# A change to a kernel

A Trainium2 kernel in raw Bass. Each change is traced through the code before it is run; then its result is given, and at the end why.

## The inputs

From the reference program:

~~~python
D_MODEL = 1024
BATCH = 1
SEQ = 512
DEPTH = 2
N_MIXERS = 2
SB_HEADS = 16
SB_HEAD_DIM = D_MODEL // SB_HEADS
Q_BLOCK = 128
D_RNN = (D_MODEL * 5) // 4
LRU_BLOCKS = 10
LRU_BLOCK_W = D_RNN // LRU_BLOCKS
CONV_W = 4
LRU_C = 8.0
D_FF = ((8 * D_MODEL // 3 + 127) // 128) * 128
N_SUB = 3
MACARON_W = 0.5
EPS = 1e-6
N_SB_LAYERS = (DEPTH + 1) // 2
N_LRU_LAYERS = DEPTH // 2
HEAD_DIM = 64
ROPE_THETA = 10000.0
RMS_EPS = 1e-6
N_BRANCH = 3
A_HEADS = 6
A_WIDTH = A_HEADS * HEAD_DIM
A_BLOCK = 256
A_TOPK = 3
A_QCHUNK = 32
B_HEADS = 6
B_WIDTH = B_HEADS * HEAD_DIM
B_KV_DIM = HEAD_DIM
B_TOPK = 256
B_IDX_HEADS = 4
B_IDX_DIM = HEAD_DIM
B_QCHUNK = 128
C_GROUPS = ((128, 1), (512, 4), (2048, 16))
C_SLOTS = 4
C_HEADS = C_SLOTS * len(C_GROUPS)
C_WIDTH = C_SLOTS * HEAD_DIM
C_BLOCK = 128
IN_WIDTH = sum(IN_SPLITS)
IN_OFFSETS = tuple(int(o) for o in np.cumsum(IN_SPLITS)[:-1])
_drawn_inputs = setup_inputs
def setup_inputs(seed=0):
    out = dict(first_inputs(seed))
    for name, value in second_inputs(seed + 1).items():
        if name != "x":
            out[name + "_2"] = value
    return out
def setup_inputs(seed=0):
    import zlib
    import numpy as np
    out = dict(_drawn_inputs(seed))
    spreads = {}
    factors = {'lru_b_r': 5.628, 'norm_g_2': 5.272, 'final_norm_g_2': 2.808}
    for name, (base, spread) in spreads.items():
        noise = np.random.default_rng([zlib.crc32(name.encode()), seed]).standard_normal(out[name].shape)
        drawn = base * np.exp(spread * noise) if base else spread * noise
        out[name] = jnp.asarray(drawn.astype(out[name].dtype))
    for name, factor in factors.items():
        out[name] = (out[name] * factor).astype(out[name].dtype)
    return out
~~~

## The kernel

This version passes the check below. Parts that the changes do not touch are left out, as marked.

~~~python
from contextlib import ExitStack
import numpy as np
import concourse.bass as bass
from concourse import mybir
F32 = mybir.dt.float32
F32R = mybir.dt.float32r
ALU = mybir.AluOpType
ACT = mybir.ActivationFunctionType
AX = mybir.AxisListType
P = 128
MASKED = -1.0e30
NOT_CAUSAL = -3.0e38
PICKED = -3.4e38
PICKED_BELOW = -3.2e38
ENGINES = ("PE", "ACT", "DVE", "POOL")
COMBOS = ((0, 0), (0, 1), (1, 0))
# ... lines 17 to 21 left out
        self.engine, self.steps, self.count, self.passed, self.newest = engine, steps, {}, {}, (None, 0)
    def up(self, sem, *step, by=1):
        n = self.count[id(sem)] = self.count.get(id(sem), 0) + by
        self.newest = (sem, n)
        if step:
            self.steps[step] = (sem, n)
        return sem, by
    def mark(self, *step):
        self.steps[step] = self.newest
    def wait_ge(self, sem, value):
        if value > self.passed.get(id(sem), 0):
            self.passed[id(sem)] = value
            self.engine.wait_ge(sem, value)
def build(nc, t, out):
    S, D = t["x"].shape[1:]
    KD = D // P
    NT = S // P
    FF = t["ffn_w_down"].shape[2]
    RNN = t["lru_w_out"].shape[1]
    NB = RNN // P
    HD = 64
    PANEL = 2 * P
# ... lines 44 to 50 left out
    HALF = (slice(0, S // 2), slice(S // 2, S))
    with ExitStack() as ctx:
        def sb(name, shape, dt=F32):
            return ctx.enter_context(nc.sbuf_tensor(name, shape, dt))
        def sem(name):
            return ctx.enter_context(nc.semaphore(name))
# ... lines 57 to 59 left out
        H = (sb("h_high", [P, KD, S], F32R), sb("h_low", [P, KD, S], F32R))
        with nc.sbuf_tensor("y_plain", [P, 2, KD, S], F32) as y_plain:
            pass
        Y = (sb("y_high", [P, KD, S], F32R), sb("y_low", [P, KD, S], F32R))
# ... lines 64 to 70 left out
        ident = sb("ident", [P, P])
# ... lines 72 to 74 left out
        rope_c = sb("rope_c", [P, S])
        rope_s = sb("rope_s", [P, S])
# ... lines 77 to 88 left out
        psum = ctx.enter_context(nc.psum_tensor("psum", [P, 8, 512], F32))
        flat = psum[:, :, :].rearrange("p b c -> p (b c)")
        s_product, s_turn, s_attend, s_sums = (sem(n) for n in ("product_summed", "transposed", "attention_summed", "column_sums"))
        s_high, s_taken, s_square, s_act = (sem(n) for n in ("w_high_cast", "psum_taken", "normed_act", "activated"))
        s_low, s_gemv, s_norm, s_vec = (sem(n) for n in ("w_low_left", "mod_summed", "normed_dve", "vector_done"))
# ... lines 94 to 99 stand in the diff
        steps, base_of = {}, {}
        counting = [True]
        def at(*step):
            return steps.get(step, (None, 0)) if counting[0] else steps[step]
        def fence(q, name):
            for engine in ENGINES:
                q.wait_ge(*at("past", name, engine))
        def tiles(first, *shape):
# ... lines 108 to 136 left out
        EARLY = NB - KD
# ... lines 138 to 151 left out
        def piece(src, k, first=0):
# ... lines 153 to 155 left out
        def panel(stage, what, pieces, low="DVE"):
# ... lines 157 to 162 left out
        def back_panels(stage, row0, w, nk, last=True):
# ... lines 164 to 167 left out
        def ffn_panels(stage):
            layer, which = FFN[stage]
            w = t["ffn_w_gu"][layer, which]
            for row, nk in ROWS_OF_FF:
                for c0 in range(row, row + nk, 2):
                    parts = [((name, c0), [piece(w[:, part + c0 * P:part + c0 * P + PANEL], KD)]) for part, name in ((0, "gate"), (FF, "up"))]
# ... lines 174 to 179 left out
        def plan():
# ... lines 181 to 194 left out
            for n0 in range(0, NB, 2):
                parts = [((name, n0), [piece(w[:, part + n0 * P:part + n0 * P + PANEL], KD)]) for part, name in ((0, "gate"), (RNN, "x"))]
                parts = parts if n0 == 0 else parts[::-1]
# ... lines 198 to 260 left out
        AFTER = {"f0": "sb", "sb": "f1", "f1": "f2", "f2": "lru", "lru": "f3", "f3": "h0", "h0": "h1", "h1": "end2"}
# ... lines 262 to 274 left out
        MOD_OF = {"f0": (0, 0, 0.5), "sb": (0, 1, 1.0), "f1": (0, 2, 0.5), "f2": (1, 0, 0.5), "lru": (1, 1, 1.0), "f3": (1, 2, 0.5)}
        def gain_of(name, j):
            return {"end1": lambda: v("final_norm_g", j), "h0": lambda: v("norm_g_2", j), "h1": lambda: v("norm_g_2", KD + j)}.get(name, lambda: gain_in[:, j:j + 1])()
        def shift_of(name, j):
            if name not in MOD_OF:
                return None
            layer, sub, _ = MOD_OF[name]
# ... lines 282 to 307 left out
        def hybrid_views(layer):
# ... lines 309 to 314 left out
            def spare(i, j0, j1):
                return y_plain[:, i, j0:j1, :]
# ... lines 317 to 342 left out
            def turn(name, c0, m):
# ... lines 344 to 361 left out
            for p in range(-1, len(L.pairs)):
                for w in range(2):
                    for item in L.beside[p][w]:
                        L.bank_of[item] = 6 + len(L.bank_of) % 2
            kinds = {"b_g": "gate", "c_g": "gate", "m_g": "merge", "c_v": "turned"}
            L.what = lambda name, c0: "tokens" if (name, c0) == ("c_v", 0) else kinds.get(name, "rope")
            def last_tile(name, c0):
                return 0 if (name, c0) == ("b_g", 256) else 1
            def begun(p, w):
                return [(name, c0) for how, name, c0, m in L.beside[p][w] if how == "product" and m == 0]
            def done(p, w):
# ... lines 373 to 379 stand in the diff
                       ("a_q", 256): [L.aq[:, 2, :], L.ak[:, 0, :]], ("a_k", 128): [L.ak[:, 1, :], L.ak[:, 2, :]],
                       ("b_q", 0): [L.bq[0][:, 0, :], L.bq[1][:, 0, :]], ("b_q", 256): [L.bq[2][:, 0, :], L.bk[:, 0, :]]}
            for g in range(3):
                for name, dst in (("c_q", L.cq[g]), ("c_k", L.ck[g])):
                    L.dests[name, 256 * g] = [dst[:, 0, :], dst[:, 1, :]]
            L.gates = {("b_g", 0): L.bg[:, 0:2, :], ("b_g", 256): L.bg[:, 2:3, :], ("c_g", 0): L.cg, ("a_g", 128): L.ag[:, 1:3, :]}
            def parts(name, c0):
                return {("i_k", 0): (HD,), ("b_q", 256): (P, HD)}.get((name, c0), (P, P))
            def dilation(name, c0):
                return (1, 4, 16)[c0 // PANEL] if name in ("c_q", "c_k") else 1
# ... lines 390 to 394 left out
            def rows(p):
# ... lines 396 to 405 left out
            def width(p):
# ... lines 407 to 414 left out
            order = [("i_q", 0), ("i_k", 0), ("a_q", 0), ("a_q", 256), ("a_k", 128), ("a_v", 256), ("c_q", 0), ("c_k", 0),
                     ("c_q", 256), ("c_k", 256), ("c_v", 256), ("b_q", 0), ("b_q", 256), ("c_q", 512), ("c_k", 512), ("c_v", 512)]
            rotated = [u for u in order if u in L.dests]
            stage = f"h{layer}"
            def x_left(name, c0):
                if name == "a_v":
                    return [("av_turned", stage)]
                if name == "c_v":
                    return [("cv_turned", stage, c0)]
                more = [("bv_turned", stage)] if (name, c0) == ("b_q", 256) else []
                return more + [("swapped", stage, name, c0)] + [("rope_cos", stage, name, c0, m) for m in range(len(L.dests[name, c0]))]
            def y_left(name, c0):
                return [("roped", stage, name, c0, len(L.dests[name, c0]) - 1)]
            def x_free(name, c0):
                at_ = order.index((name, c0))
                return x_left(*order[at_ - 1]) if at_ else []
# ... lines 431 to 440 stand in the diff
            L.k_of = lambda kind, h: (L.ak[(h % 2) * HD:(h % 2) * HD + HD, h // 2, :] if kind == "A" else L.bk[(h % 2) * HD:(h % 2) * HD + HD, 0, :])
            L.v_of = lambda kind, h, kt: L.av[:, kt, h * HD:(h + 1) * HD] if kind == "A" else L.bv[:, kt, :]
            return L
# ... lines 444 to 447 left out
        def tensor(q):
# ... lines 449 to 453 left out
            def take_pair():
                b = only[0]
                if b is None:
                    b = 2 * (turn_of[0] % 4)
                    turn_of[0] += 1
                for bank in (b, b + 1):
                    wait_free(bank)
                return b
            def wait_free(bank):
                for step in free[bank]:
                    q.wait_ge(*at(*step))
            def free_pair(b, *done):
                free[b] = free[b + 1] = list(done)
            def turn():
# ... lines 468 to 472 left out
                last = mod_panels.index((layer, sub, part, KD // 2 - 1))
                q.wait_ge(*at("mod_sum", last))
# ... lines 475 to 493 left out
            def product(key, X, x_ready, ks, n, widths=(P, P)):
# ... lines 495 to 499 left out
                for at_k, k in enumerate(ks):
# ... lines 501 to 504 left out
                    for m, width in enumerate(widths):
                        for a, b in COMBOS:
                            mm = e.matmul(psum[0:width, base + m, :], wv[a][:, at_k, c0:c0 + width], X[b][:, k, :],
# ... lines 508 to 512 left out
            def product_tiles(key, X, x_ready, ks):
# ... lines 514 to 518 left out
                for m in range(2):
                    wait_free(base + m)
                    for at_k, k in enumerate(ks):
# ... lines 522 to 524 left out
                        for a, b in COMBOS:
                            mm = e.matmul(psum[:, base + m, :], wv[a][:, at_k, m * P:(m + 1) * P], X[b][:, k, :],
# ... lines 527 to 530 left out
            def product_tokens(key, X, x_ready, n):
# ... lines 532 to 536 left out
                for tt in range(NT):
                    for k in range(KD):
# ... lines 539 to 542 left out
                        for a, b in COMBOS:
                            o = (base + tt // 2) * 512 + (tt % 2) * PANEL
                            mm = e.matmul(flat[:, o:o + n], X[b][:, k, tt * P:(tt + 1) * P], wv[a][:, k, :],
# ... lines 546 to 587 left out
            def first_products(stage):
                for h in range(2):
                    for p, what in enumerate(FIRST[stage]):
# ... lines 591 to 600 left out
                        for at_ in range(2 * KD):
# ... lines 602 to 604 left out
                            for a, b in COMBOS:
                                first, last = (a, b) == COMBOS[0] and k == 0, (a, b) == COMBOS[-1] and k == KD - 1
# ... lines 607 to 705 left out
                def beside(part, u):
                    key = (stage, part, u)
                    if part == 2:
                        free_pair(product_tokens(key, H, hr, PANEL), ("qkv", part, u))
                        return
                    b = product_tiles(key, H, hr, range(KD))
                    for m in range(2):
                        free[b + m] = [("qkv_tile", part, u, m)]
# ... lines 714 to 833 left out
            def hybrid(layer):
# ... lines 835 to 988 left out
                def panel_tile(name, c0, m):
                    key, bank = (stage, name, c0), L.bank_of["product", name, c0, m]
# ... lines 991 to 996 left out
                    wait_free(bank)
                    tokens = L.what(name, c0) == "tokens"
                    for tt in (2 * m, 2 * m + 1) if tokens else (0,):
                        for k in range(KD):
# ... lines 1001 to 1003 left out
                            for a, b in COMBOS:
                                first, last = k == 0 and (a, b) == COMBOS[0], k == KD - 1 and (a, b) == COMBOS[-1]
                                if tokens:
                                    mm = e.matmul(psum[:, bank, (tt % 2) * PANEL:(tt % 2 + 1) * PANEL], H[b][:, k, tt * P:(tt + 1) * P], wv[a][:, k, :],
                                                  start=first, stop=last)
                                else:
                                    mm = e.matmul(psum[:, bank, :], wv[a][:, k, m * P:(m + 1) * P], H[b][:, k, :], start=first, stop=last)
                    mm.then_inc(*q.up(s_product, "product_tile", *key, m))
                    if m == L.last_tile(name, c0):
                        q.mark("w_done", i)
                    free[bank] = [("evicted", stage, "product", name, c0, m)]
                def tile_turned(name, c0, m):
                    bank = L.bank_of["turn", name, c0, m]
                    wait_free(bank)
# ... lines 1018 to 1027 stand in the diff
                        if how == "turn":
                            tile_turned(name, c0, m)
                        else:
                            panel_tile(name, c0, m)
                def lse_turns():
                    for x in range(2):
                        q.wait_ge(*at("scores_taken", stage, n_pairs - 1, x))
# ... lines 1035 to 1052 left out
                for bank in (2, 3):
                    free[bank] = [("turned_taken", stage, n_pairs - 1, x) for x in range(2)]
                for g in range(3):
                    free[L.lse_bank[g]] = [("lse", stage, g)]
                free[OUT] = [("out_taken", stage, n_pairs - 1)]
                only[0] = None
                q.mark("past", (stage, "heads"), "PE")
# ... lines 1060 to 1075 stand in the diff
                        for b in range(3):
                            o = b * D + jj * PANEL
                            base = columns("m_g", o)
                            free_pair(base, ("merge_gate", stage, "m_g", o))
# ... lines 1080 to 1086 left out
                    for b, (k0, k1) in enumerate(MERGED):
                        base = base_of["branch", stage, jj, b] = take_pair()
                        for m in range(2):
                            for k in range(k0, k1):
                                q.wait_ge(*at("y_high", stage, k))
                                q.wait_ge(*at("y_low", stage, k))
                                for x, y in COMBOS:
                                    mm = e.matmul(psum[:, base + m, :], wv[x][:, k, m * P:(m + 1) * P], Y[y][:, k, :],
                                                  start=(k == k0 and (x, y) == (0, 0)), stop=(k == k1 - 1 and (x, y) == COMBOS[-1]))
                        mm.then_inc(*q.up(s_product, "branch", stage, jj, b))
# ... lines 1097 to 1135 left out
        def scalar(q):
            e = q.engine
            stream = [0]
            def split_to(i):
                for m, kind, x in entries_to(stream, i):
                    if kind == "w":
                        key, pieces, _ = panels[x]
# ... lines 1143 to 1157 left out
            def squares(name, c, h=None):
                if h is None:
                    fence(q, ("norm", name))
                    dst, where = n_acc, slice(0, S)
# ... lines 1162 to 1164 left out
                else:
                    i, dst = square_of(c, h)
# ... lines 1167 to 1406 left out
            def hybrid(layer):
                stage = f"h{layer}"
                L = hybrid_views(layer)
                def rope_copy(name, c0):
                    for step in L.x_free(name, c0):
                        q.wait_ge(*at(*step))
                    parts, n = L.parts(name, c0), len(L.dests[name, c0])
# ... lines 1414 to 1446 left out
                e.copy(L.rope_x[:, 0, :], taken_product(key)[:, 0, :]).then_inc(*q.up(s_taken, "av_columns", stage))
# ... lines 1448 to 1476 left out
                def evict(how, name, c0, m):
                    what, last = L.what(name, c0), m == L.last_tile(name, c0)
                    src = psum[:, L.bank_of[how, name, c0, m], :]
                    step = ("evicted", stage, how, name, c0, m)
                    if how == "turn":
                        q.wait_ge(*at("tile_turned", stage, name, c0, m))
                        if name == "b_q":
                            e.copy(L.bv, src[:, 0:NT * HD].rearrange("p (n c) -> p n c", n=NT)).then_inc(*q.up(s_taken, *step))
                            q.mark("bv", stage)
                            return
                        g = c0 // PANEL
                        if g == 2:
                            q.wait_ge(*at("head_out", stage, 4))
                        e.copy(L.cv[g][:, :, m * P:(m + 1) * P], src.rearrange("p (n c) -> p n c", n=NT)).then_inc(*q.up(s_taken, *step))
                        if m:
                            q.mark("cv", stage, g)
# ... lines 1493 to 1506 stand in the diff
                        e.activation(L.gates[name, c0][:, m, :], src, ACT.Silu).then_inc(*q.up(s_taken, *step))
                        if name == "b_g":
                            e.preload_act_table_set("natural_log_exp_and_others")
                        if last:
                            q.mark("gate", stage, name, c0)
                    if what == "tokens":
                        q.wait_ge(*at("head_out", stage, 2))
                        e.copy(L.cv[0][:, 2 * m:2 * m + 2, :], src.rearrange("p (t c) -> p t c", c=PANEL)).then_inc(*q.up(s_taken, *step))
                        if last:
                            q.mark("cv", stage, 0)
                    if what == "merge":
                        for before in L.sg_free(c0 // D, 0):
                            q.wait_ge(*at(*before))
# ... lines 1520 to 1523 left out
                def finish(p):
# ... lines 1525 to 1529 left out
                    dil = (1, 4, 16)[g]
                    dst, src = L.og[g][ti], psum[:, 5, :]
                    if dil > 1:
                        dst, src = dst.rearrange("p (j r) -> p r j", r=dil), src.rearrange("p (r j) -> p r j", r=dil)
                    q.wait_ge(*at("head_out", stage, p))
                    e.copy(dst, src).then_inc(*q.up(s_act, "out_taken", stage, p))
                q.mark("past", (stage, "heads_begin"), "ACT")
                def lse_rows():
                    q.wait_ge(*at("head_out", stage, n_pairs - 2))
                    for g, dil in enumerate((1, 4, 16)):
                        src, dst = psum[0:4, L.lse_bank[g], :], L.lse_rows[g]
                        if dil > 1:
                            src, dst = src.rearrange("p (r j) -> p r j", r=dil), dst.rearrange("p (j r) -> p r j", r=dil)
# ... lines 1543 to 1567 stand in the diff
                    if p == n_pairs - 1:
                        for g in range(3):
                            q.wait_ge(*at("mix_exponent", stage, g))
                            e.activation(L.lse_rows[g], L.lse_rows[g], ACT.Exp).then_inc(*q.up(s_act, "mix_exp", stage, g))
                    cast(p, 1)
                q.mark("past", (stage, "heads"), "ACT")
# ... lines 1574 to 1604 left out
            e.copy(vec[:, KD:n_vec], psum[:, base_of.get("vec", 0), 0:n_vec - KD]).then_inc(*q.up(s_act, "vec"))
# ... lines 1606 to 1620 left out
        def vector(q):
# ... lines 1622 to 1635 left out
            def turn():
# ... lines 1637 to 2020 left out
            def hybrid(layer):
# ... lines 2022 to 2024 left out
                def rope_rest(name, c0, *after):
                    dil, parts = L.dilation(name, c0), L.parts(name, c0)
                    for m, dst in enumerate(L.dests[name, c0]):
                        p = parts[m]
                        src, cos, sin, to = L.rope_x[0:p, m, :], rope_c[0:p, :], L.rope_y[0:p, m, :], dst[0:p, :]
                        if dil > 1:
                            src, cos, sin = (a.rearrange("p (j r) -> p j r", r=dil) for a in (src, cos, sin))
                            to = to.rearrange("p (r j) -> p j r", r=dil)
                        q.wait_ge(*at("swapped", stage, name, c0))
                        q.wait_ge(*at("rope_tables"))
                        if m:
                            for step in after:
                                q.wait_ge(*at(*step))
                            e.tensor_tensor(to, src, cos, ALU.mult).then_inc(*q.up(s_vec, "rope_cos", stage, name, c0, m))
                        e.tensor_tensor(L.rope_y[0:p, m, :], L.rope_y[0:p, m, :], rope_s[0:p, :], ALU.mult).then_inc(*q.up(s_vec))
                        q.wait_ge(*q.newest)
                        q.wait_ge(*at("rope_cos", stage, name, c0, m))
                        e.tensor_tensor(to, to, sin, ALU.add).then_inc(*q.up(s_vec, "roped", stage, name, c0, m))
# ... lines 2043 to 2063 left out
                def some(k):
                    for n in rounds[:k]:
                        row, m8 = L.score[:, ROW_AT[n]:ROW_AT[n] + P * (n + 1)], L.best[:, 8 * n:8 * n + 8]
                        q.wait_ge(*at("index_masked", stage))
                        q.wait_ge(*picked.get(n, (None, 0)))
# ... lines 2069 to 2083 left out
                rope_rest("a_q", 256)
                take((stage, "a_k", 128))
                some(5)
                rope_rest("a_k", 128)
                take((stage, "a_v", 256))
                some(6)
                take((stage, "a_g", 128))
# ... lines 2091 to 2096 stand in the diff
                        return causal[:, :], ("causal_made",)
                    if kind == "B":
                        return L.score, ("selected", stage)
                    return L.masks[g], ("mask", stage, g)
                def take_scores(p, x):
                    kind, ti, g = L.pairs[p]
                    buf, width, o = L.SS[2 * (p % 2) + x], L.width(p), L.score_at(p, x)
                    mask, made = mask_of(p)
                    fence(q, (stage, "heads_begin"))
                    q.wait_ge(*at("scores", stage, p))
                    q.wait_ge(*at(*made))
# ... lines 2108 to 2112 left out
                    m.then_inc(*q.up(s_vec, "scores_taken", stage, p, x))
                def row_max(p, x):
                    buf, m0 = L.SS[2 * (p % 2) + x], 16 * (2 * (p % 2) + x)
                    q.wait_ge(*at("scores_taken", stage, p, x))
# ... lines 2117 to 2134 left out
                def lse_add(p, x):
                    kind, ti, g = L.pairs[p]
                    m0 = 16 * (2 * (p % 2) + x)
                    if kind == "C":
                        sums = L.lse[g][:, :, 2 * ti + x]
                        q.wait_ge(*at("log_sum", stage, p, x))
                        e.tensor_tensor(sums, sums, L.stat[:, m0:m0 + 4], ALU.add).then_inc(*q.up(s_vec, "lse_added", stage, p, x))
# ... lines 2142 to 2152 stand in the diff
                        q.wait_ge(*at("lse", stage, g))
                    e.tensor_tensor(mix, rows[0], rows[1], ALU.max).then_inc(*q.up(s_vec))
                    q.wait_ge(*q.newest)
                    e.tensor_tensor(mix, mix, rows[2], ALU.max).then_inc(*q.up(s_vec))
                    q.wait_ge(*q.newest)
                    for g in range(3):
                        e.tensor_tensor(rows[g], rows[g], mix, ALU.subtract).then_inc(*q.up(s_vec, "mix_exponent", stage, g))
                    for g in range(3):
                        q.wait_ge(*at("mix_exp", stage, g))
                    e.tensor_tensor(mix, rows[0], rows[1], ALU.add).then_inc(*q.up(s_vec))
                    q.wait_ge(*q.newest)
                    e.tensor_tensor(mix, mix, rows[2], ALU.add).then_inc(*q.up(s_vec))
                    q.wait_ge(*q.newest)
                    e.reciprocal(mix, mix).then_inc(*q.up(s_vec))
# ... lines 2167 to 2169 left out
                    m.then_inc(*q.up(s_vec, "mix_weights", stage))
# ... lines 2171 to 2185 left out
                for p in range(-1, n_pairs + 1):
                    if p + 1 < n_pairs:
                        for x in range(2):
                            take_scores(p + 1, x)
                    if p >= 1:
                        gate_out(p - 1)
# ... lines 2192 to 2198 stand in the diff
                    if p + 1 < n_pairs:
                        for x in range(2):
                            weights(p + 1, x)
# ... lines 2202 to 2208 stand in the diff
                        for x in range(2):
                            lse_add(p + 1, x)
                    if p == n_pairs - 1:
                        mix_weights()
                q.mark("past", (stage, "heads"), "DVE")
# ... lines 2214 to 2223 stand in the diff
                    q.wait_ge(*q.newest)
                    q.wait_ge(*at("gate", stage, "c_g", 0))
                    e.tensor_tensor(L.cg[:, m, :], L.cg[:, m, :], L.og[0][m], ALU.mult).then_inc(*q.up(s_vec, "mixed_gated", stage, m))
                    split_low(stage, 6 + m, 6 + m, L.cg[:, m, :])
                q.mark("past", (stage, "mixed"), "DVE")
# ... lines 2229 to 2232 left out
                for jj in range(KD // 2):
# ... lines 2234 to 2237 left out
                    dst = L.merged[:, 2 * jj:2 * jj + 2, :]
# ... lines 2239 to 2241 left out
                    for b in range(3):
                        base = base_of.get(("branch", stage, jj, b), 0)
                        q.wait_ge(*at("branch", stage, jj, b))
                        q.wait_ge(*at("merge_gate", stage, "m_g", b * D + jj * PANEL))
                        e.tensor_tensor(L.sg[b], L.sg[b], psum[:, base:base + 2, :], ALU.mult).then_inc(*q.up(s_vec, "merged_part", stage, jj, b))
                        q.wait_ge(*q.newest)
                        if b == 1:
                            fence(q, (stage, "mixed"))
                            e.tensor_tensor(dst, L.sg[0], L.sg[1], ALU.add).then_inc(*q.up(s_vec))
                        if b == 2:
                            e.tensor_tensor(dst, dst, L.sg[2], ALU.add).then_inc(*q.up(s_vec, "merged", stage, jj))
# ... lines 2253 to 2276 left out
        def gpsimd(q):
# ... lines 2278 to 2334 left out
            def rglru():
                stage = "lru"
                def second(n0):
# ... lines 2338 to 2348 left out
            def hybrid(layer):
                stage = f"h{layer}"
                L = hybrid_views(layer)
                def rope_cos(name, c0, *after):
                    dil, p = L.dilation(name, c0), L.parts(name, c0)[0]
                    src, cos, to = L.rope_x[0:p, 0, :], rope_c[0:p, :], L.dests[name, c0][0][0:p, :]
                    if dil > 1:
                        src, cos = (a.rearrange("p (j r) -> p j r", r=dil) for a in (src, cos))
                        to = to.rearrange("p (r j) -> p j r", r=dil)
                    q.wait_ge(*at("roped_in", stage, name, c0))
                    q.wait_ge(*at("swapped", stage, name, c0))
                    q.wait_ge(*at("rope_tables"))
                    for step in after:
                        q.wait_ge(*at(*step))
                    e.tensor_tensor(to, src, cos, ALU.mult).then_inc(*q.up(s_pool, "rope_cos", stage, name, c0, 0))
# ... lines 2364 to 2375 left out
                m.then_inc(*q.up(s_pool, "index_masked", stage))
# ... lines 2377 to 2384 left out
                def groups_rows():
                    sel = L.sel[0:4, :, :]
                    q.wait_ge(*at("head_out", stage, len(L.pairs) - 2))
                    e.memset(sel, 1.0).then_inc(*q.up(s_pool))
                    q.wait_ge(*q.newest)
                    e.affine_select(out=sel, in_=sel, pattern=[[P, 2], [1, P]], compare_op=ALU.is_ge, fill=0.0, base=0, channel_multiplier=-HD).then_inc(
                        *q.up(s_pool))
                    q.wait_ge(*q.newest)
                    e.affine_select(out=sel, in_=sel, pattern=[[-P, 2], [-1, P]], compare_op=ALU.is_gt, fill=0.0, base=HD, channel_multiplier=HD).then_inc(
                        *q.up(s_pool, "mix_sel", stage))
                def dilated_mask(g):
                    mk = L.masks[g]
                    if g == 2:
                        for x in range(2):
                            q.wait_ge(*at("scores_taken", stage, 4, x))
                    e.memset(mk, 0.0).then_inc(*q.up(s_pool))
                    q.wait_ge(*q.newest)
                    if g == 0:
# ... lines 2403 to 2405 left out
                        m.then_inc(*q.up(s_pool, "mask", stage, g))
                        return
                    m = e.affine_select(out=mk, in_=mk, pattern=[[0, 4], [-1, P]], compare_op=ALU.is_ge, fill=MASKED, base=0, channel_multiplier=1)
                    if g == 1:
                        m.then_inc(*q.up(s_pool, "mask", stage, g))
                        return
                    m.then_inc(*q.up(s_pool))
                    n_sub = S // 16
                    for u in range(1, P // n_sub):
                        blk = mk.rearrange("p (n c) -> p n c", n=4)[:, :, (u - 1) * n_sub:u * n_sub]
# ... lines 2416 to 2426 stand in the diff
                    for w, (a, b) in L.spans(p):
# ... lines 2428 to 2437 stand in the diff
                        groups_rows()
                q.mark("past", (stage, "heads"), "POOL")
                take((stage, "m_g", 2 * D))
                q.mark("past", (stage, "mixed"), "POOL")
                for jj in range(KD // 2):
                    if jj:
                        for b in range(3):
                            take((stage, "m_g", b * D + jj * PANEL))
# ... lines 2446 to 2452 left out
            e.affine_select(out=ident[:, :], in_=ones[:, :], pattern=[[1, P]], compare_op=ALU.is_equal, fill=0.0, base=0, channel_multiplier=-1).then_inc(
# ... lines 2454 to 2467 left out
        def sync(q):
# ... lines 2469 to 2474 left out
            def load_entry(m):
# ... lines 2476 to 2479 left out
                for first, n, k, src in pieces:
                    e.dma_start(raw[raw_at[m]][:, first:first + n].rearrange("p (k n) -> p k n", k=k), src).then_inc(
                        *q.up(s_raw[raw_at[m]], "landed", m, by=16))
            def split_to(i):
                last = raw_of["w", min(i + 2, len(panels) - 1)]
# ... lines 2485 to 2512 left out
            def rglru():
# ... lines 2514 to 2516 left out
                e.dma_start(lru_wr, t["lru_w_r"][0].rearrange("n k j -> k n j")).then_inc(*q.up(s_gate_w, by=16))
                e.dma_start(lru_wi, t["lru_w_i"][0].rearrange("n k j -> k n j")).then_inc(*q.up(s_gate_w, "gate_w", by=16))
# ... lines 2519 to 2523 left out
            def hybrid(layer):
                stage = f"h{layer}"
                L = hybrid_views(layer)
                def swap(name, c0):
                    parts, n = L.parts(name, c0), len(L.dests[name, c0])
                    q.wait_ge(*at("roped_in", stage, name, c0))
                    for step in L.y_free(name, c0):
                        q.wait_ge(*at(*step))
                    for r in range(0, parts[0], HD):
                        m = sum(1 for p in parts[:n] if p > r)
                        for a, b in ((r, r + 32), (r + 32, r)):
                            e.dma_start(L.rope_y[a:a + 32, 0:m, :], L.rope_x[b:b + 32, 0:m, :]).then_inc(*q.up(s_swap, "swapped", stage, name, c0, by=16))
                def copy_half(which, dst, *after):
                    for step in after:
                        q.wait_ge(*at(*step))
                    e.dma_start(dst[HD:P, :, :], dst[0:HD, :, :]).then_inc(*q.up(s_dup, "copied_half", stage, which, by=16))
# ... lines 2540 to 2545 left out
                copy_half("ik", L.ik, ("roped", stage, "i_k", 0, 0))
                swap("a_q", 0)
                take((stage, "a_q", 256))
                swap("a_q", 256)
                take((stage, "a_k", 128))
                swap("a_k", 128)
# ... lines 2552 to 2560 stand in the diff
                        copy_half("bk", L.bk, ("roped", stage, "b_q", 256, 0), ("roped", stage, "b_q", 256, 1))
                    for name, c0 in L.begun(p, 0):
                        take((stage, name, c0))
                    swaps(p, 0)
                    for name, c0 in L.begun(p, 1):
# ... lines 2566 to 2573 left out
                if layer:
                    fence(q, (stage, "merged"))
                    e.dma_start(end_gain, t["final_norm_g_2"].partition_broadcast(P)).then_inc(*q.up(s_end, "end_gain", by=16))
            def load_first(i):
                e.dma_start(first_mods[i].rearrange("p (k n) -> p k n", k=2), mod_piece(i)[3]).then_inc(*q.up(s_first[i], "first_mods", i, by=16))
            e.dma_start(t_rows[0:KD, 0, :], t["c"].rearrange("a (n p) -> (a n) p", p=P)).then_inc(*q.up(s_c, "c_in", by=16))
# ... lines 2580 to 2586 left out
            for g, names in list(enumerate(groups))[1:]:
                r = 0
                for name, n in names:
# ... lines 2590 to 2595 left out
                    e.dma_start(t_rows[r:r + n, g, :], src).then_inc(*q.up(s_tab, "tables", by=16))
# ... lines 2597 to 2600 left out
            e.dma_start(rope_c[:, :], t["rope_cos"]).then_inc(*q.up(s_rope, by=16))
            e.dma_start(rope_s[:, :], t["rope_sin"]).then_inc(*q.up(s_rope, "rope_tables", by=16))
# ... lines 2603 to 2621 left out
        def _(e):
            sync(Line(e, steps))
        @block.tensor
        def _(e):
            tensor(Line(e, steps))
        @block.scalar
        def _(e):
            scalar(Line(e, steps))
        @block.vector
        def _(e):
            vector(Line(e, steps))
        @block.gpsimd
        def _(e):
# ... lines 2635 to 2663 left out
~~~

## The check

Each version is built for the chip and then run in the instruction-level simulator with its race detector on. The run must end, and the outputs must be finite and agree with the reference within bounds. A version can fail by a data race, a semaphore race, a deadlock, NaN or inf, wrong values, a read of memory that it has not written, or a refusal by the build. The simulator fills memory that was never written with NaN and refuses most reads of bytes that still belong to an earlier tile. The race detector takes semaphore waits and drains, with what follows from them, as order. Queue order serves between TensorE's matmuls and transposes, except in the row-tile case below; on another engine it does not order a compute instruction's write after an earlier compute instruction's read, whatever the distance. It also counts as data races, when nothing orders them, two engines on one PSUM bank and 32-partition quadrant, reads included; two matmuls from different row tiles of one tiling mode into one bank and quadrant; and two Pool instructions in which different Q7 cores both read or both write the same 16 partitions, the cores being counted from each operand's start partition. A wait on an engine's compute instruction covers its earlier compute instructions. Most reads of SBUF or PSUM bytes last written under another tensor's name are refused, padding included.

## Change 1, to the kernel above

~~~diff
--- before.py
+++ after.py
@@ -94,6 +94,7 @@
         s_plow, s_const, s_pool = (sem(n) for n in ("w_low_left_pool", "constants_made", "pool_done"))
         s_raw = [sem(f"raw_loaded{i}") for i in range(NRAW)]
         s_end = sem("end_gain_loaded")
+        s_swap_tile = [sem(f"swapped_tile{i}") for i in range(2)]
         s_first = [sem(f"first_mods{i}") for i in range(KD)]
         s_c, s_in, s_tab, s_rope, s_swap, s_out, s_gate_w, s_dup = (sem(n) for n in (
             "c_loaded", "x_loaded", "tables_loaded", "rope_loaded", "swapped", "stored", "gate_w_loaded", "copied_half"))
@@ -373,7 +374,11 @@
                 if p < -1:
                     return []
                 return [(name, c0) for how, name, c0, m in L.beside[p][w] if how == "product" and m == last_tile(name, c0)]
-            L.begun, L.done, L.last_tile = begun, done, last_tile
+            def to_rotate(p, w):
+                if p < -1:
+                    return []
+                return [(name, c0, m) for how, name, c0, m in L.beside[p][w] if how == "product" and L.what(name, c0) == "rope"]
+            L.begun, L.done, L.last_tile, L.to_rotate = begun, done, last_tile, to_rotate
             L.place_of = {("c_k", 256): 2, ("b_q", 0): 4, ("b_q", 256): 4, ("c_q", 512): 8, ("c_k", 512): 6}
             L.lse_bank = (0, 1, 4)
             L.dests = {("i_q", 0): [L.iq[:, 0, :], L.iq[:, 1, :]], ("i_k", 0): [L.ik[:, 0, :]], ("a_q", 0): [L.aq[:, 0, :], L.aq[:, 1, :]],
@@ -431,10 +436,30 @@
             def y_free(name, c0):
                 at_ = rotated.index((name, c0))
                 return y_left(*rotated[at_ - 1]) if at_ else []
+            places = [L.rope_x[:, 0, :], L.rope_x[:, 1, :], spare(0, 5, 6)[:, 0, :]]
+            in_heads = [(name, c0, m) for name, c0 in order[order.index(("a_v", 256)) + 1:] for m in range(2)]
+            L.x_at = {tile: places[i % 3] for i, tile in enumerate(in_heads)}
+            def tile_left(name, c0, m):
+                if name == "c_v" or (name, c0, m) == ("b_q", 256, 1):
+                    turned = [("tile_turned", stage, name, c0, m)]
+                    if name == "c_v":
+                        return turned
+                else:
+                    turned = []
+                return turned + [("swapped", stage, name, c0, m), ("rope_cos", stage, name, c0, m)]
+            def x_tile_free(name, c0, m):
+                at_ = in_heads.index((name, c0, m))
+                if at_ >= 3:
+                    return tile_left(*in_heads[at_ - 3])
+                return x_left("a_v", 256) + x_left("a_k", 128)
+            def y_tile_free(name, c0, m):
+                before = rotated[rotated.index((name, c0)) - 1]
+                return [("roped", stage, *before, m)]
+            L.x_tile_free, L.y_tile_free = x_tile_free, y_tile_free
             def sg_free(b, jj):
                 if jj:
                     return [("merged", stage, jj - 1)]
-                return [x_left(*order[-1]), y_left(*rotated[-1]), [("past", (stage, "heads"), x) for x in ENGINES]][b]
+                return [[step for tile in in_heads[-3:] for step in tile_left(*tile)], [("roped", stage, *rotated[-1], m) for m in range(2)], [("past", (stage, "heads"), x) for x in ENGINES]][b]
             L.x_free, L.y_free, L.sg_free = x_free, y_free, sg_free
             L.parts, L.dilation, L.turns, L.rows, L.spans, L.width, L.score_at, L.turned_at = parts, dilation, turns, rows, spans, width, score_at, turned_at
             L.q_of = lambda kind, ti: L.aq[:, ti, :] if kind == "A" else L.bq[ti][:, 0, :]
@@ -1018,10 +1043,8 @@
                     q.wait_ge(*at("evicted", stage, "product", name, c0, m))
                     first, width = (HD, HD) if name == "b_q" else (0, P)
                     for n in range(NT):
-                        mm = e.transpose(psum[:, bank, n * width:(n + 1) * width], L.rope_x[first:P, m, n * P:(n + 1) * P], ident[first:P, first:P])
+                        mm = e.transpose(psum[:, bank, n * width:(n + 1) * width], L.x_at[name, c0, m][first:P, n * P:(n + 1) * P], ident[first:P, first:P])
                     mm.then_inc(*q.up(s_turn, "tile_turned", stage, name, c0, m))
-                    if m:
-                        q.mark(*(("bv_turned", stage) if name == "b_q" else ("cv_turned", stage, c0)))
                     free[bank] = [("evicted", stage, "turn", name, c0, m)]
                 def beside(p, w):
                     for how, name, c0, m in L.beside[p][w]:
@@ -1060,16 +1083,16 @@
                 turn_of[0] = 1
                 b = columns("m_g", 2 * D)
                 free_pair(b, ("merge_gate", stage, "m_g", 2 * D))
+                pairs = [take_pair() for _ in range(3)]
+                q.wait_ge(*at("mix_weights", stage))
+                q.wait_ge(*at("mix_sel", stage))
                 for m in range(2):
-                    b = base_of["mix", stage, m] = take_pair()
-                    q.wait_ge(*at("mix_weights", stage))
-                    q.wait_ge(*at("mix_sel", stage))
                     for g in range(3):
-                        if g == 2:
-                            q.wait_ge(*at("mixed", stage, m, 0))
-                        e.matmul(psum[:, b + g % 2, :], L.sel[0:4, m, :], L.lse_rows[g], start=True, stop=True).then_inc(
+                        bank = base_of["mix", stage, m, g] = pairs[m] + g if g < 2 else pairs[2] + m
+                        e.matmul(psum[:, bank, :], L.sel[0:4, m, :], L.lse_rows[g], start=True, stop=True).then_inc(
                             *q.up(s_attend, "mix", stage, m, g))
-                    free_pair(b, ("mixed", stage, m, 2))
+                    free_pair(pairs[m], ("mixed", stage, m, 2))
+                free_pair(pairs[2], ("mixed", stage, 1, 2))
                 q.mark("past", (stage, "mixed"), "PE")
                 for jj in range(KD // 2):
                     if jj:
@@ -1493,14 +1516,12 @@
                         return
                     q.wait_ge(*at("product_tile", stage, name, c0, m))
                     if what in ("rope", "turned"):
-                        for before in L.x_free(name, c0):
+                        for before in L.x_tile_free(name, c0, m):
                             q.wait_ge(*at(*before))
-                        dst, dil = L.rope_x[:, m, :], L.dilation(name, c0) if what == "rope" else (1, 4, 16)[c0 // PANEL]
+                        dst, dil = L.x_at[name, c0, m], L.dilation(name, c0) if what == "rope" else (1, 4, 16)[c0 // PANEL]
                         if what == "turned":
                             dst, src = dst.rearrange("p (r j) -> p r j", r=dil), src.rearrange("p (j r) -> p r j", r=dil)
                         e.copy(dst, src).then_inc(*q.up(s_taken, *step))
-                        if what == "rope" and last:
-                            q.mark("roped_in", stage, name, c0)
                     if what == "gate":
                         if name == "c_g":
                             q.wait_ge(*at("head_out", stage, 6))
@@ -1543,25 +1564,35 @@
                         q.wait_ge(*at("lse_turned", stage, g))
                         e.copy(dst, src).then_inc(*q.up(s_act, "lse", stage, g))
                 for p in range(-1, n_pairs + 1):
-                    first = L.beside[p][0]
+                    first, second = L.beside[p]
+                    turned = [item for item in first if item[0] == "turn"]
+                    made = [item for item in first if item[0] == "product"]
+                    needed = made[:1] if made[:1] == first[:1] and len(first) + len(second) > 2 else []
                     for item in L.beside[p - 1][1] if p >= 0 else ():
                         evict(*item)
+                    if first[:1] == turned[:1]:
+                        for item in turned:
+                            evict(*item)
                     cast(p, 0)
                     if p >= 1:
                         finish(p - 1)
                     if p + 1 < n_pairs:
                         exps(p + 1, 0)
-                    for item in first[:1]:
+                    for item in needed:
                         evict(*item)
                     if p + 1 < n_pairs:
                         exps(p + 1, 1)
-                    for item in first[1:]:
-                        evict(*item)
+                    if first[:1] != turned[:1]:
+                        for item in turned:
+                            evict(*item)
                     if p == n_pairs - 1:
                         lse_rows()
                     if 0 <= p < n_pairs:
                         for x in range(2):
                             turned_copy(p, x)
+                    for item in made:
+                        if item not in needed:
+                            evict(*item)
                     if p + 1 < n_pairs:
                         for x in range(2):
                             log_sum(p + 1, x)
@@ -2091,6 +2122,24 @@
                 some(6)
                 q.mark("past", (stage, "heads_begin"), "DVE")
                 rounds_of, n_pairs = {0: 5, 1: 6, 2: 6, 3: 6}, len(L.pairs)
+                def rope_tile(name, c0, m):
+                    dil, rows = L.dilation(name, c0), L.parts(name, c0)[m]
+                    src, cos, sin = L.x_at[name, c0, m][0:rows, :], rope_c[0:rows, :], L.rope_y[0:rows, m, :]
+                    to = L.dests[name, c0][m][0:rows, :]
+                    if dil > 1:
+                        src, cos, sin = (a.rearrange("p (j r) -> p j r", r=dil) for a in (src, cos, sin))
+                        to = to.rearrange("p (r j) -> p j r", r=dil)
+                    if m:
+                        q.wait_ge(*at("evicted", stage, "product", name, c0, m))
+                        if (name, c0) in L.place_of:
+                            for x in range(2):
+                                q.wait_ge(*at("scores_taken", stage, L.place_of[name, c0], x))
+                        e.tensor_tensor(to, src, cos, ALU.mult).then_inc(*q.up(s_vec, "rope_cos", stage, name, c0, m))
+                    q.wait_ge(*at("swapped", stage, name, c0, m))
+                    e.tensor_tensor(L.rope_y[0:rows, m, :], L.rope_y[0:rows, m, :], rope_s[0:rows, :], ALU.mult).then_inc(*q.up(s_vec))
+                    q.wait_ge(*q.newest)
+                    q.wait_ge(*at("rope_cos", stage, name, c0, m))
+                    e.tensor_tensor(to, to, sin, ALU.add).then_inc(*q.up(s_vec, "roped", stage, name, c0, m))
                 def mask_of(p):
                     kind, ti, g = L.pairs[p]
                     if kind == "A":
@@ -2142,11 +2191,6 @@
                 def lows(p, w):
                     for name, c0 in L.begun(p, w):
                         split_to(two_ahead_of(number[stage, name, c0]))
-                def beside(units):
-                    for name, c0 in units:
-                        if L.what(name, c0) == "rope":
-                            place = L.place_of.get((name, c0))
-                            rope_rest(name, c0, *([] if place is None else [("scores_taken", stage, place, x) for x in range(2)]))
                 def mix_weights():
                     rows, mix = L.lse_rows, L.lse_mix
                     for g in range(3):
@@ -2192,7 +2236,8 @@
                     if p + 1 < n_pairs:
                         for x in range(2):
                             row_max(p + 1, x)
-                    beside(L.done(p - 1, 1))
+                    for tile in L.to_rotate(p - 1, 0) + L.to_rotate(p - 1, 1) if p >= 0 else ():
+                        rope_tile(*tile)
                     if p >= 0:
                         lows(p - 1, 1)
                     lows(p, 0)
@@ -2202,7 +2247,6 @@
                     some(rounds_of.get(p, 0))
                     if p == 4:
                         select()
-                    beside(L.done(p, 0))
                     if p >= 1:
                         finish(p - 1)
                     if p + 1 < n_pairs:
@@ -2214,10 +2258,9 @@
                 fence(q, (stage, "heads"))
                 take((stage, "m_g", 2 * D))
                 for m in range(2):
-                    b = base_of.get(("mix", stage, m), 0)
                     for g in range(3):
                         q.wait_ge(*at("mix", stage, m, g))
-                        e.tensor_tensor(L.og[g][m], L.og[g][m], psum[:, b + g % 2, :], ALU.mult).then_inc(*q.up(s_vec, "mixed", stage, m, g))
+                        e.tensor_tensor(L.og[g][m], L.og[g][m], psum[:, base_of.get(("mix", stage, m, g), 0), :], ALU.mult).then_inc(*q.up(s_vec, "mixed", stage, m, g))
                     for g in (1, 2):
                         q.wait_ge(*q.newest)
                         e.tensor_tensor(L.og[0][m], L.og[0][m], L.og[g][m], ALU.add).then_inc(*q.up(s_vec))
@@ -2416,11 +2459,17 @@
                         q.wait_ge(*q.newest)
                         e.affine_select(out=blk, in_=blk, pattern=[[0, 4], [0, n_sub]], compare_op=ALU.is_gt, fill=MASKED,
                                         base=u * n_sub, channel_multiplier=-1).then_inc(*q.up(s_pool, "mask", stage, g))
-                def beside(units):
-                    for name, c0 in units:
-                        if L.what(name, c0) == "rope":
-                            place = L.place_of.get((name, c0))
-                            rope_cos(name, c0, *([] if place is None else [("scores_taken", stage, place, x) for x in range(2)]))
+                def rope_begin(name, c0):
+                    dil, rows = L.dilation(name, c0), L.parts(name, c0)[0]
+                    src, cos, to = L.x_at[name, c0, 0][0:rows, :], rope_c[0:rows, :], L.dests[name, c0][0][0:rows, :]
+                    if dil > 1:
+                        src, cos = (a.rearrange("p (j r) -> p j r", r=dil) for a in (src, cos))
+                        to = to.rearrange("p (r j) -> p j r", r=dil)
+                    q.wait_ge(*at("evicted", stage, "product", name, c0, 0))
+                    if (name, c0) in L.place_of:
+                        for x in range(2):
+                            q.wait_ge(*at("scores_taken", stage, L.place_of[name, c0], x))
+                    e.tensor_tensor(to, src, cos, ALU.mult).then_inc(*q.up(s_pool, "rope_cos", stage, name, c0, 0))
                 def weights(p):
                     buf, m0 = L.SS[2 * (p % 2) + 1], 16 * (2 * (p % 2) + 1)
                     q.wait_ge(*at("one_over", stage, p, 1))
@@ -2428,10 +2477,11 @@
                         m = e.tensor_scalar(buf[:, a:b], buf[:, a:b], L.stat[:, m0 + 12 + w:m0 + 13 + w], None, ALU.mult)
                     m.then_inc(*q.up(s_pool, "weights", stage, p, 1))
                 for p in range(-1, len(L.pairs) + 1):
-                    beside(L.done(p - 1, 1))
+                    for name, c0, m in L.to_rotate(p - 1, 0) + L.to_rotate(p - 1, 1) if p >= 0 else ():
+                        if m == 0:
+                            rope_begin(name, c0)
                     if p + 1 < len(L.pairs):
                         weights(p + 1)
-                    beside(L.done(p, 0))
                     if p in (-1, 1, 5):
                         dilated_mask((-1, 1, 5).index(p))
                     if p == len(L.pairs) - 1:
@@ -2552,9 +2602,14 @@
                 take((stage, "a_v", 256))
                 take((stage, "a_g", 128))
                 def swaps(p, w):
-                    for name, c0 in L.done(p, w):
-                        if L.what(name, c0) == "rope":
-                            swap(name, c0)
+                    for name, c0, m in L.to_rotate(p, w):
+                        q.wait_ge(*at("evicted", stage, "product", name, c0, m))
+                        for step in L.y_tile_free(name, c0, m):
+                            q.wait_ge(*at(*step))
+                        for r in range(0, L.parts(name, c0)[m], HD):
+                            for a, b in ((r, r + 32), (r + 32, r)):
+                                e.dma_start(L.rope_y[a:a + 32, m, :], L.x_at[name, c0, m][b:b + 32, :]).then_inc(
+                                    *q.up(s_swap_tile[m], "swapped", stage, name, c0, m, by=16))
                 for p in range(-1, len(L.pairs) + 1):
                     swaps(p - 1, 1)
                     if p == 5:
~~~

### Trace

1. The hunks, in order.
   - The semaphores `s_swap_tile[0..1]` are added.
   - `to_rotate(p, w)` lists rope tiles `(name, c0, m)`.
   - `places` gives three row buffers: `rope_x[:,0]`, `rope_x[:,1]` and `y_plain[:,0,5]`. `x_at` cycles 20 tiles through them. `x_tile_free`, `y_tile_free` and `sg_free` are per tile.
   - PE transposes read `x_at`, and the marks `bv_turned` and `cv_turned` go.
   - The mix matmuls use three bank pairs and drop the wait on `mixed` g 0.
   - ACT evicts into `x_at`, drops the `roped_in` mark and reorders evictions.
   - DVE gets `rope_tile`, Pool gets `rope_begin`, and both run one loop later for tiles of window 0 whose unit ends there.
   - Sync issues swaps per tile.

2. Which tile sits where? `in_heads` holds c_q0 (0,1), c_k0 (2,3), c_q256 (4,5), c_k256 (6,7), c_v256 (8,9), b_q0 (10,11), b_q256 (12,13), c_q512 (14,15), c_k512 (16,17), c_v512 (18,19). Place is index mod 3. Tile 2 takes the spare row, tile 13 takes `rope_x[:,1]`, and tile 19 takes `rope_x[:,1]`.

3. Can an eviction overwrite a tile still read? Tile 3 waits `tile_left` of tile 0: `swapped` (the DMA read) and `rope_cos` (the Pool read). Tile 16 waits on tile 13, b_q256 m=1, whose list also holds `tile_turned`, because PE reads partitions 64 to 127. Tile 11 waits only on `tile_turned` of tile 8, which is never rotated. Tiles 0 to 2 wait `av_turned` plus the swap and cos steps of a_k 128. All readers are covered.

4. Is `rope_y` safe? The swap of c_k0 m=0 waits `("roped", stage, "c_q", 0, 0)`, the last DVE read of that half. For c_q0 the predecessor is a_k 128, whose `roped` steps for m=0 and m=1 come from `rope_rest`. For c_q512 the predecessor is b_q256, which has two dests, so both names exist. b_q256 m=1 copies 64 rows, and `rope_tile` reads `0:64`.

5. Do the new semaphores race? A full tile makes four DMAs of 16, so `swapped` is 64 on `s_swap_tile[m]`; b_q256 m=1 adds 32. The next DMAs on the same m start only after `roped` of the previous one, which DVE reaches after waiting that full count. No two tiles share a semaphore in flight, so the partial-count danger that the Trainium skill (DMA page) gives for shared semaphores does not arise between tiles. Within one tile only the total is awaited.

6. `rope_tile` by hand, m=1. The cos product is written after `evicted`, with `place_of` waits for reused dests. `rope_y` is scaled after `swapped`; `wait_ge(*q.newest)` covers both DVE writes before the add. For m=0 the cos product is Pool's and is awaited through `rope_cos`. Shapes follow `rope_rest`, rearranged for dilation. The dropped `rope_tables` wait was already taken on both engines by the earlier `rope_rest` and `rope_cos` calls.

7. Dropping `swapped` before Pool's cos removes an implied order after the previous unit's `roped`. Does `to` need it? Reused dests carry `scores_taken` waits. For c_q0, the eviction itself waits `rope_cos` of a_k m=1 on DVE, after `some(5)`. What c_q0, c_k0 and c_q256 overlay is in left-out lines; no printed conflict appears.

8. Missing names at the second pass? `at` indexes `steps` directly when not counting. `cv_turned`, `bv_turned`, `roped_in` and the four-part `swapped` survive in `x_left`, `rope_copy` users, `swap` and `rope_rest`. For the heads units, the printed callers no longer reach them: `x_tile_free` calls `x_left` only for a_v and a_k, and `sg_free` uses `tile_left`. `copy_half("bk", ...)` finds `roped` for b_q256 m=0 and 1.

9. The mix banks. `turn_of[0] = 1` gives columns banks 2,3; then `pairs` are 4, 6 and 0. For m=0 the banks are 4, 5, 0; for m=1 they are 6, 7, 1. Six distinct banks mean no matmul writes a bank DVE reads. `take_pair` waits the free lists of all of them, including the lse banks 0, 1 and 4. `free_pair(pairs[2], ("mixed", stage, 1, 2))` covers banks 0 and 1, since the m=0 reads are earlier on DVE. DVE reads `base_of` with m and g.

10. `sg_free` at jj=0: the last three tiles, 17 to 19, occupy all three places, and their steps cover swap, cos and turn. `sg[1]` waits both halves of c_k512 `roped`.

11. The spare row is `y_plain[:,0,5]`, which shares bytes with the high Y chunk k=5. Its first access in heads is ACT's copy of tile 2 under the name `y_plain`, so reads find it written under that name. Its last use is tile 17. By the printed branch matmuls, chunk 5 is consumed under the `y_high` name. Whether other spare views touch row 5, and when chunk 5 is stored, is in left-out lines.

12. Can the order stall? A rope tile of window (p,0) is now rotated in DVE loop p+1, after `take_scores(p + 2)`; formerly in loop p if its unit ended in that window. A pair p+2 needing it would lock. Window 1 tiles already had this distance. The `beside` table is left out, so no cycle can be shown.

13. ACT order: turns first in the window are evicted early. `needed` is the first product when it comes first in its window and the two windows hold more than two items, which frees its bank for the next item in banks 6/7. Remaining products follow `turned_copy`, which needs PE transposes. With three items the third reuses the bank released early. With two in window 1 as well, the PE order decides, and it is not printed.

14. Sync: neighbouring tiles alternate m, so two tiles of one unit in a window do not wait on each other's `rope_y` half. Two tiles of the same m in one window 0 would hold sync until DVE's next loop; the table is unseen.

15. Weighing: no printed data race, semaphore race, missing step or illegal operand was found. The riskiest new access is the copy into `places[2]`, closed against its own readers by `tile_left(*in_heads[at_ - 3])`. What stays open is the schedule behind `L.beside`, where a deadlock would be met first, and then a spare-row overlap. The forecast is a pass, with deadlock the main alternative.

Verdict before the run: it passes the check (chance of passing: 68 in 100).

### Result

The version passed the check. It also gave the right result on a Trainium2 chip.

## Why change 1 passed

A near version failed with a semaphore race:

~~~text
SemaphoreRace: DVE (I-23498) waits for semaphore $132 swapped >= 352, which can be met by SP (I-599) (incremented it to 304), SP (I-600) (incremented it to 320), SP (I-601) (incremented it to 336), SP (I-602) (incremented it to 352) and also by SP (I-605) (incremented it to 368), SP (I-606) (incremented it to 384), SP (I-607) (incremented it to 400), SP (I-608) (incremented it to 416): on hardware the wait may pass after either.
~~~

From that version to this one:

~~~diff
--- before.py
+++ after.py
@@ -95,4 +95,5 @@
         s_raw = [sem(f"raw_loaded{i}") for i in range(NRAW)]
         s_end = sem("end_gain_loaded")
+        s_swap_tile = [sem(f"swapped_tile{i}") for i in range(2)]
         s_first = [sem(f"first_mods{i}") for i in range(KD)]
         s_c, s_in, s_tab, s_rope, s_swap, s_out, s_gate_w, s_dup = (sem(n) for n in (
@@ -2609,5 +2610,5 @@
                             for a, b in ((r, r + 32), (r + 32, r)):
                                 e.dma_start(L.rope_y[a:a + 32, m, :], L.x_at[name, c0, m][b:b + 32, :]).then_inc(
-                                    *q.up(s_swap, "swapped", stage, name, c0, m, by=16))
+                                    *q.up(s_swap_tile[m], "swapped", stage, name, c0, m, by=16))
                 for p in range(-1, len(L.pairs) + 1):
                     swaps(p - 1, 1)
~~~

The easiest place to break was the swap's completion count. `y_tile_free` returns `[("roped", stage, *before, m)]`, so the DMAs of one unit's m=1 tile do not wait for DVE to finish its m=0 tile. Both tiles can be in flight. With one semaphore, a wait for the first tile's total can be met partly by the second's increments.

The near version counted on `s_swap`. Units i_q, i_k, a_q 0, a_q 256 and a_k bring it to 64+32+64+64+64 = 288. The four DMAs of c_q 0 m=0 give 304 to 352, and those of m=1 give 368 to 416. These are the message's values, so the pair is very likely these two tiles, in DVE's `q.wait_ge(*at("swapped", stage, name, c0, m))`.

With `*q.up(s_swap_tile[m], ...)`, the next DMAs on a semaphore wait for `roped` of the same m. DVE signals that after passing the previous full count.

The rule comes from the message. The Trainium skill's DMA page supports it: two DMAs in flight on one semaphore can satisfy a wait early, so each in-flight slot needs its own.

The trace in hindsight. The forecast was right. Step 5 decided it: "The next DMAs on the same m start only after `roped` of the previous one", which is enough only with one semaphore per m: the near version had the same wait, but on its shared semaphore the other m's DMAs were not held by it. Steps 7, 11, 12, 13 and 14 rested partly on left-out lines: the overlays of c_q 0, c_k 0 and c_q 256, the other spare views, and `L.beside`. Step 6's claim that `rope_tables` was already awaited on Pool also rests on calls not printed. The pass settles the deadlock doubt of steps 12 to 14 and the overlap doubts of 7 and 11 for the check; the chip run gave the right result too. Step 5 could have named c_q 0 m=0 and m=1 as tiles in flight together.

To carry over. When a per-unit DMA handshake is split into per-tile ones, check whether tiles may now be in flight together on one semaphore. Each concurrent slot with a wait of its own needs its own, and its next DMAs must follow the consumer's wait or the increments that this wait counts.
